# A change to a kernel

A Trainium2 kernel in raw Bass. Each change is traced through the code before it is run; then its result is given, and at the end why.

## The inputs

From the reference program:

~~~python
D_MODEL = 1024
BATCH = 1
SEQ = 256
DEPTH = 1
D_CONV = D_MODEL
CONV_WIDTH = 3
N_HEADS = 16
HEAD_DIM = 64
D_ATTN = N_HEADS * HEAD_DIM
ATTN_PATTERNS = ((128, 1), (512, 4), (2048, 16))
QB = 128
IN_COLS = 4 * D_CONV + 4 * D_ATTN + 2 * D_MODEL
EPS = 1e-6
DEPTH_2 = 2
N_MEM = 256
MAIN_W = 3 * D_MODEL // 4
N_HEADS_2 = MAIN_W // HEAD_DIM
MEM_HEADS = 4
MEM_W = D_MODEL - MAIN_W
MEM_HEAD_DIM = MEM_W // MEM_HEADS
MIX_W = MAIN_W + MEM_W
NSA_KV_HEADS = 1
NSA_KV_W = NSA_KV_HEADS * HEAD_DIM
CMP_LEN = 32
CMP_STRIDE = 16
CMP_HIDDEN = 4 * HEAD_DIM
SLC_BLOCK = 64
SLC_TOPK = 16
WINDOW = 512
NSA_Q_CHUNK = 64
FORCE_SCORE = 1.0e4
MOBA_BLOCK = 256
MOBA_TOPK = 3
MOBA_Q_CHUNK = 8
REL_BUCKETS = 32
REL_MAX_DIST = 128
D_FF = 2816
CONV_W = 3
N_A = DEPTH_2 // 2
N_B = DEPTH_2 - N_A
ALPHA = (2.0 * DEPTH_2) ** 0.25
BETA = (8.0 * DEPTH_2) ** -0.25
LN_EPS = 1e-5
NEG_INF = -1e30
TINY = 1e-30
A_IN = sum(A_IN_SIZES)
B_IN_SIZES = (MAIN_W, MEM_W)
B_IN = sum(B_IN_SIZES)
def setup_inputs(seed=0):
    out = dict(first_inputs(seed))
    for name, value in second_inputs(seed + 1).items():
        if name != "x":
            out[name + "_2"] = value
    return out
def setup_inputs(seed=0):
    import zlib
    import numpy as np
    out = dict(_drawn_inputs(seed))
    spreads = {}
    factors = {'norm_g': 3.77,
     'b_merge': 8.0,
     'final_g': 2.834,
     'a_cmp_pe_k_2': 8.0,
     'a_cmp_w1_k_2': 3.04,
     'a_cmp_w2_k_2': 3.168,
     'a_cmp_pe_v_2': 5.93,
     'a_w_mem_kv_2': 2.859,
     'b_w_mem_kv_2': 2.878,
     'ffn_conv_b_2': 8.0}
    for name, (base, spread) in spreads.items():
        noise = np.random.default_rng([zlib.crc32(name.encode()), seed]).standard_normal(out[name].shape)
        drawn = base * np.exp(spread * noise) if base else spread * noise
        out[name] = jnp.asarray(drawn.astype(out[name].dtype))
    for name, factor in factors.items():
        out[name] = (out[name] * factor).astype(out[name].dtype)
    return out
~~~

## The kernel

This version passes the check below. Parts that the changes do not touch are left out, as marked.

~~~python
from contextlib import ExitStack
import numpy as np
import concourse.bass as bass
from concourse import mybir
F32 = mybir.dt.float32
F32R = mybir.dt.float32r
BF16 = mybir.dt.bfloat16
ALU = mybir.AluOpType
ACT = mybir.ActivationFunctionType
AX = mybir.AxisListType
P = 128
T = 256
NT = T // P
D = 1024
KT = D // P
DH = 64
PAIRS1 = 8
PAIRS2 = 6
NCMP = 15
CMP_STRIDE, CMP_LEN = 16, 32
CMP = 16
FT = 2816 // P
EPS_RMS, EPS_LN = 1e-6, 1e-5
ALPHA = 4.0 ** 0.25
# ... lines 25 to 29 left out
CAUSAL = P + T
RING = 3
PER1 = 9
B_FIRST = KT
B_MIX = B_FIRST + PAIRS1 * PER1
B_KM0 = B_MIX + 3 * KT
# ... lines 36 to 39 left out
B_KM = B_ROWS0 + KT
B_FFN0 = B_KM + 2
B_VM = B_FFN0 + 3 * FT
B_MOBA = B_VM + 2
B_QK = B_MOBA + PAIRS2
B_ROWS1 = B_QK + 2 * PAIRS2 + 2
B_FFN1 = B_ROWS1 + KT
N_BLOCKS = B_FFN1 + 3 * FT
# ... lines 48 to 50 left out
FETCHED = {nm: (0, 1, 2, 3, 4, 5) if nm in ("n0", "n3") else (4, 5, 0, 1, 2, 3)
           for nm in ("n0", "n1", "n2", "n3", "n4")}
WARM_SETUP = 12
WARM_START = 5
SPLIT = 192
WARM_PAIR = 6
WARM_SCORES = 4
def cmp_block(n):
# ... lines 59 to 68 stand in the diff
    m = (b - B_DEEP) % DEEP
    return RING + m if m < RING else (B_DEEP + m) % RING
def loads_of(b):
    if b < B_DEEP:
        return b // RING + 1
    earlier = len(range(home_of(b), B_DEEP, RING)) if home_of(b) < RING else 0
    return earlier + (b - B_DEEP) // DEEP + 1
def loads_per(b, blocks):
    return blocks // (RING if b < B_DEEP else DEEP)
class Chain:
    def __init__(self, engine, sem, per=0):
        self.engine, self.sem, self.per, self.n, self.i = engine, sem, per, 0, 0
    def begin(self, i):
        self.i, self.n = i, 0
    def link(self, instruction):
        self.n += 1
        instruction.then_inc(self.sem, 1)
        self.engine.wait_ge(self.sem, self.i * self.per + self.n if self.per else self.n)
    def end(self):
        assert self.n == self.per, self.n
def build_program(nc, a):
    ctx = ExitStack()
    with ctx:
# ... lines 92 to 99 left out
        raw = [sb(f"raw{n}", [P, KT, P]) for n in range(RING)]
        wh = [sb(f"wh{n}", [P, KT, P], F32R) for n in range(RING)]
        wl = [sb(f"wl{n}", [P, KT, P], F32R) for n in range(RING)]
# ... lines 103 to 110 left out
        mixh = sb("mixh", [P, 2, KT, T], F32R)
        mixl = sb("mixl", [P, 2, KT, T], F32R)
        gates = sb("gates", [P, 2, KT, T])
# ... lines 114 to 150 left out
        t_dg = sb("t_dg", [P, 4, T])
        t_d, t_e, t_f, t_g = [t_dg[:, n, :] for n in range(4)]
# ... lines 153 to 156 left out
        convf = sb("convf", [P, 2, FT, 4])
        half = sb("half", [P, 1])
        xf = pt[:, :, :, :].rearrange("p b a (s t) -> p (b a s) t", s=2)
        blk = pt[:, 0, 0, :].rearrange("p (s l n) -> p s l n", s=2, l=16)
        onehot = sc[0:33, 0, 0, :]
# ... lines 162 to 168 stand in the diff
        sq = pr[:, 0, :, :].rearrange("p h c -> p (h c)")
        landed = [sem(f"landed{n}") for n in range(DEEP)]
        split_h, split_l, used = sem("split_h"), sem("split_l"), sem("used")
# ... lines 172 to 179 left out
        S = {}
# ... lines 181 to 194 left out
        def norm_wait(engine, nm, what, count):
            before = norms.index(nm) - first_norm.get(what, 0)
            engine.wait_ge(S[nm, what], before * per_norm[what] + count)
        for ph in ("p1", "p3", "p5", "pm3", "pm5"):
            for what in ("s", "max", "exp", "prob", "turned", "pt_act", "pt_dve", "o", "oh", "ol"):
                S[ph, what] = sem(f"{ph}_{what}")
        for ph in ("p1", "p3", "p5"):
# ... lines 202 to 205 left out
        for ph in ("p2", "f0", "f1"):
# ... lines 207 to 217 left out
        def _(sp):
# ... lines 219 to 221 left out
            for t in range(NT):
                sp.dma_start(x_tok[:, t, :], a["x"][0, t * P:(t + 1) * P, :]).then_inc(x_in[t], 16)
            sp.dma_start(gbt[:, :, :], a["gains_t"]).then_inc(gains_in, 16)
            for b in range(RING):
                load(b, slot_of(b))
            sp.dma_start(convw[:, :, :], a["conv_t"]).then_inc(consts_in, 16)
            sp.dma_start(bm[:, :, :], a["b_merge_t"]).then_inc(consts_in, 16)
            sp.dma_start(onehot[:, :], a["distance_hot"]).then_inc(consts_in, 16)
            sp.dma_start(relb[0:32, :], a["rel_bias_2"]).then_inc(consts_in, 16)
            sp.dma_start(convf[:, :, :, :], a["conv_f_t"]).then_inc(consts_in, 16)
            sp.dma_start(pe_kv[:, :, :], a["pe_t"]).then_inc(consts_in, 16)
            sp.dma_start(w2[:, :, :, :], a["w2_t"]).then_inc(consts_in, 16)
            with sp.Fori(1, B_DEEP // RING) as i:
                for n in range(RING):
                    sp.wait_ge(split_l, i * RING + (n - RING + 1))
                    load(i * RING + n, n)
# ... lines 238 to 245 stand in the diff
            count = (N_BLOCKS - B_DEEP) // DEEP
            with sp.Fori(1, count) as i:
                for n in range(DEEP):
                    b = B_DEEP + n
                    sp.wait_ge(split_l, i * DEEP + (b - DEEP + 1))
                    load(i * DEEP + b, home_of(b))
            for b in range(B_DEEP + count * DEEP, N_BLOCKS):
                sp.wait_ge(split_l, b - DEEP + 1)
                load(b, home_of(b))
            for t in range(NT):
                norm_wait(sp, "n5", "z", 2 * t + 2)
                sp.dma_start(a["out"][0, t * P:(t + 1) * P, :], x_tok[:, t, :]).then_inc(out_done, 16)
            sp.wait_ge(out_done, 16 * NT)
        @block.gpsimd
        def _(pool):
# ... lines 261 to 300 left out
            def relative(ph, i, per):
                if i > 0:
                    pool.wait_ge(S[ph, "max"], i * per)
# ... lines 304 to 327 left out
            norm_wait(pool, "n1", "x", 2)
            load_gb(a["ln1_g_2"][0], a["ln1_b_2"][0])
            for nm, g, b, row in (("n2", "ln2_g_2", "ln2_b_2", 0),
                                  ("n3", "ln1_g_2", "ln1_b_2", 1),
                                  ("n4", "ln2_g_2", "ln2_b_2", 1)):
                for t in range(NT):
                    rstd(nm, t, EPS_LN)
                if nm == "n3":
# ... lines 336 to 341 left out
                rstd("n5", t, EPS_LN)
# ... lines 343 to 358 stand in the diff
                    if t:
                        norm_wait(act, nm, "var", t)
                    act.activation(sq[:, :], z[:, t, :], ACT.Square,
                                   bias=st[:, 4 + t:5 + t] if centred else 0.0,
                                   accum_out=st[:, 6 + t:7 + t]).then_inc(S[nm, "var"], 1)
                    if t == 0 and soon is not None:
                        refill(0, soon)
            def norm_high(nm, g, b):
                shift = [0.0 if b is None else gbt[:, b, k:k + 1] for k in range(KT)]
# ... lines 368 to 388 left out
            def raw_high(k):
# ... lines 390 to 393 left out
                act.activation(xh[:, k, :], xf[:, k, :], ACT.Copy).then_inc(S["n0", "xh"], 1)
# ... lines 395 to 408 left out
            act.activation(t_d[:, :], bank[0][:, 0:T], ACT.Copy).then_inc(spread_s, 1)
            act.wait_ge(consts_in, 16 * 7)
            act.activation(bmh[:, :, :], bm[:, :, :], ACT.Copy, scale=0.5).then_inc(ach, 1)
            chain.n += 1
            act.wait_ge(ach, chain.n)
            def scaled_high(k):
                act.wait_ge(used, k + 1)
                act.wait_ge(p1_xm, k + 1)
                act.activation(xh[:, k, :], xf[:, k, :], ACT.Copy).then_inc(p1_xh, 1)
# ... lines 418 to 425 left out
            def first(i):
                def made(p):
                    act.wait_ge(used, i * PER1 + (B_FIRST + p + 1))
# ... lines 429 to 435 left out
                act.activation(k_s[:, :], bank[1][:, 0:T], ACT.Copy).then_inc(S["p1", "free_act"], 1)
                again(1)
                made(2)
                act.activation(t_a[:, :], bank[2][:, 0:T], ACT.Copy).then_inc(S["p1", "free_act"], 1)
# ... lines 440 to 473 left out
            def merge(i, buf=0):
                act.wait_ge(S["p2", "m"], i + 1)
                act.activation(mh[:, buf, :], t_c[:, :], ACT.Copy, scale=0.5).then_inc(S["p2", "mh"], 1)
            for j in range(KT // 2):
                b = 6 * j + B_MIX - (j > 0)
                refill(0, b)
                refill(0, b + 1)
# ... lines 481 to 490 stand in the diff
                    act.wait_ge(mem_in, 16)
                if j < 2:
                    part = slice(j * KT // 2, (j + 1) * KT // 2)
                    act.activation(memh[:, part, :], memf[:, part, :], ACT.Copy).then_inc(mem_h, 1)
            def refills(b0, n):
                for b in range(b0, b0 + n):
                    refill(0, b)
            def memory_keys(b):
# ... lines 499 to 510 stand in the diff
            def o_high(ph, i, j, b):
                act.wait_ge(S[ph, "o"], i + 1)
                act.activation(oh[:, bass.ds(j, 1), :], bank[b][:, 0:T].unsqueeze(1), ACT.Copy
# ... lines 514 to 518 left out
            def finish(ph, r0):
                if ph == "pm3":
                    pt_evac(ph, 1, pt[:, 0, 0, :], bank[2][:, :])
                refill(0, r0)
                refill(0, r0 + 1)
                if ph != "pm3":
                    pt_evac(ph, 1, pt[:, 0, 0, :], bank[2][:, :])
                refill(0, r0 + 2)
                o_high(ph, 0, PAIRS2, 2)
                memory_exps(ph, 1)
                refill(0, r0 + 3)
# ... lines 530 to 539 stand in the diff
            act.activation(kw2[0:DH, :], bank[1][DH:P, 0:T], ACT.Copy).then_inc(S["p3", "free_act"], 1)
            act.activation(kw2[DH:P, :], bank[1][DH:P, 0:T], ACT.Copy).then_inc(S["p3", "free_act"], 1)
            act.wait_ge(S["p3", "blk"], 1)
            act.activation(blkh[:, :, :, :], blk[:, :, :, :], ACT.Copy).then_inc(S["p3", "blkh"], 1)
# ... lines 544 to 548 left out
            def queries(i):
                n = QUERY_BLOCK[i]
                act.wait_ge(used, pair_at(n) + 1)
# ... lines 552 to 566 left out
            act.activation(ks2[0:DH, 0:CMP], bank[3][0:DH, 128:144], ACT.Copy).then_inc(S["p3", "cmp"], 1)
            act.activation(ks2[DH:P, 0:CMP], bank[3][0:DH, 128:144], ACT.Copy).then_inc(S["p3", "cmp"], 1)
# ... lines 569 to 590 left out
            def nsa(i):
# ... lines 592 to 605 left out
                else:
                    memory_exps("pm3", 0)
                if i + 4 < PAIRS2:
                    queries(i + 4)
                elif i < 4:
                    refill(0, pair_at(6 + i))
                o_high("p3", i, i, 7)
# ... lines 613 to 624 stand in the diff
                                   bias=convf[:, layer, bass.ds(i, 1), 3], scale=convf[:, layer, bass.ds(i, 1), 2]
                                   ).then_inc(S[ph, "base"], 1)
                def gelu(i):
                    act.wait_ge(S[ph, "free_a"], i + 1)
                    act.activation(t_b[:, :], t_a[:, :], ACT.Gelu_apprx_tanh).then_inc(S[ph, "g"], 1)
                def high(i, c):
                    act.wait_ge(S[ph, "m"], i + 1)
                    act.activation(mh[:, c, :], t_c[:, :], ACT.Copy).then_inc(S[ph, "mh"], 1)
                def products(j):
                    first = isinstance(j, int) and j == 0
                    b = b0 if first else b0 - 1
                    act.wait_ge(used, j * 6 + (b + 1))
# ... lines 637 to 641 left out
                    act.wait_ge(used, j * 6 + (b + 3))
                    base(j * 2 + 1, 1)
# ... lines 644 to 653 stand in the diff
                with act.Fori(1, FT // 2 - 1) as j:
# ... lines 655 to 668 stand in the diff
            refill(0, B_QK - 1)
            def moba(i):
                b = B_QK + 2 * i
                act.wait_ge(used, b + 1)
                act.activation(q_s[:, :], bank[0][:, 0:T], ACT.Copy, scale=-0.125
                               ).then_inc(S["p5", "free_act"], 1)
                refill(0, b)
                act.wait_ge(used, b + 2)
                act.activation(k_s[:, :], bank[1][:, 0:T], ACT.Copy).then_inc(S["p5", "free_act"], 1)
# ... lines 678 to 688 left out
            for n in range(2):
                act.wait_ge(used, b + 1 + n)
                act.activation(qall[:, PAIRS2 + n, :], bank[n][:, 0:T], ACT.Copy, scale=-0.125
# ... lines 692 to 694 left out
            pt_evac("p5", 2 * PAIRS2 - 1, pt[:, 0, 0, 0:CAUSAL], bank[5][:, 0:CAUSAL])
            refill(0, b + 1)
# ... lines 697 to 723 stand in the diff
                    else:
                        norm_wait(dve, nm, "turned", k // 2 * 2 + 2)
                    ps = turned_x(nm, k)
                    if b is None:
                        dve.tensor_scalar(xf[:, k, :], ps, gbt[:, g, k:k + 1], None, ALU.mult
                                          ).then_inc(S[nm, "xf"], 1)
                    else:
                        dve.tensor_scalar(xf[:, k, :], ps, gbt[:, g, k:k + 1], gbt[:, b, k:k + 1],
                                          ALU.mult, ALU.add).then_inc(S[nm, "xf"], 1)
                def low_of(k):
                    if k < 6:
                        norm_wait(dve, nm, "xf", FETCHED[nm].index(k) + 1)
                    else:
                        norm_wait(dve, nm, "xf_act", k - 5)
                    norm_wait(dve, nm, "xh", k + 1)
# ... lines 739 to 748 stand in the diff
                    low_of(0)
                    for k in FETCHED[nm][4:]:
                        fetch(k)
# ... lines 752 to 757 stand in the diff
                if x_from:
                    norm_wait(dve, x_from, "x", 2)
# ... lines 760 to 775 left out
                else:
                    ins.then_inc(S[nm, "sum"], 1)
                norm_wait(dve, nm, "half", 2)
                chain.link(add_up(1, slice(0, D // 2), 2))
                dve.wait_ge(used, last_block + 1)
# ... lines 781 to 784 left out
                else:
                    ins.then_inc(S[nm, "sum"], 1)
# ... lines 787 to 800 left out
                for t in range(NT):
                    norm_wait(dve, nm, "rstd", t + 1)
                    norm_wait(dve, nm, "mean" if centred else "sum", t + 1)
# ... lines 804 to 816 left out
            def gained(nm, t):
                dve.wait_ge(gb_in, 16 + 32 * (norms.index(nm) - 1))
                return dve.tensor_tensor(x_tok[:, t, :], z[:, t, :], gb[:, 0, :], ALU.mult)
# ... lines 820 to 822 left out
            def tail_step(nm, n):
                if n % 2 == 0:
                    gained(nm, n // 2).then_inc(S[nm, "off"], 1)
                else:
                    shifted(nm, n // 2)
# ... lines 828 to 971 left out
            def part_c(i, b, c):
                dve.wait_ge(used, b)
                if i == 0:
                    dve.wait_ge(S["p1", "free_act"], 5 * PAIRS1 + 5)
                dve.scalar_tensor_tensor(out=t_a[:, :].unsqueeze(1), in0=gates[:, 0, bass.ds(i, 1), :], scalar=1.0,
                                         in1=bank[2 * c][:, 0:T].unsqueeze(1), op0=ALU.add, op1=ALU.mult
                                         ).then_inc(S["p2", "free_a"], 1)
            def part_a(i, b, c):
                dve.wait_ge(used, b)
# ... lines 981 to 984 left out
                dve.wait_ge(S["p2", "free_a"], i + 1)
                c2.link(dve.tensor_tensor(t_c[:, :], t_a[:, :], t_b[:, :], ALU.add))
                c2.end()
                dve.sem_inc(S["p2", "m"], 1)
            def part_low(i, c):
                dve.wait_ge(S["p2", "mh"], i + 1)
                dve.scalar_tensor_tensor(out=ml[:, c, :], in0=t_c[:, :], scalar=0.5, in1=mh[:, c, :].bitcast(F32),
                                         op0=ALU.mult, op1=ALU.subtract).then_inc(S["p2", "ml"], 1)
            for j in range(KT // 2):
# ... lines 994 to 998 left out
                part_low(2 * j, 0)
                part_c(2 * j + 1, b + 3, 1)
# ... lines 1001 to 1017 stand in the diff
                    dve.tensor_reduce(mx[:, 2 * h:2 * h + 2],
# ... lines 1019 to 1024 left out
                    scale_probs(ph, 0, h, rden, causal=False)
            def finish(ph, r0):
# ... lines 1027 to 1058 stand in the diff
            dve.wait_ge(used, b + 1)
            chain.link(dve.memset(blk[:, :, :, :], 0.0))
            for s in range(2):
                for par in range(2):
                    src = bank[0][s * DH:(s + 1) * DH, 0:T].rearrange("p (n l) -> p l n", l=16)
                    for lo in range(2):
                        dst = blk[par * DH:(par + 1) * DH, s, 8 * lo:8 * lo + 8, 0:NCMP]
                        taps = pe_kv[par * DH:(par + 1) * DH, s, 8 * lo:8 * lo + 8].unsqueeze(2)
                        ins = dve.tensor_tensor(dst, src[:, par:16:2, lo:lo + NCMP],
                                                taps.to_broadcast([DH, 8, NCMP]), ALU.add)
# ... lines 1069 to 1075 stand in the diff
            refill(0, b + 2)
            dve.wait_ge(used, b + 4)
# ... lines 1078 to 1085 left out
            def filler(i):
                n = FILL_BLOCK[i]
                bk = bank[PAIR_BANK[n]]
                dve.wait_ge(used, pair_at(n) + 1)
                if i < 2:
                    dve.tensor_scalar(qall[:, PAIRS2 + i, :], bk[:, 0:T], -0.125, None, ALU.mult
                                      ).then_inc(S["p3", "fill"], 1)
                elif i == 3:
                    dve.tensor_copy(vm[:, :, :], bk[:, :].rearrange("p (t c) -> p t c", t=NT)
                                    ).then_inc(S["p3", "fill"], 1)
# ... lines 1096 to 1133 left out
            for n in range(4):
                refill(0, cmp_block(2 * n))
                if n == 3:
                    dve.wait_ge(used, cmp_block(2 * n + 1) + 1)
# ... lines 1138 to 1151 left out
            def nsa(i):
# ... lines 1153 to 1184 left out
                else:
                    memory_softmax("pm3", 0)
# ... lines 1187 to 1189 left out
                    memory_probs("pm3", 0)
                if i + 4 < PAIRS2:
                    refill(0, pair_at(QUERY_BLOCK[i + 4]))
                elif i < 4:
                    filler(i)
                o_low("p3", i, i, 7)
# ... lines 1196 to 1202 stand in the diff
                cf = Chain(dve, dchf[layer], 1)
                def taps(i, c):
# ... lines 1205 to 1209 left out
                    dve.scalar_tensor_tensor(out=t_a[:, 2:T], in0=bank[2 * c][:, 0:T - 2],
                                             scalar=convf[:, layer, bass.ds(i, 1), 0], in1=t_a[:, 2:T],
                                             op0=ALU.mult, op1=ALU.add).then_inc(S[ph, "free_a"], 1)
                    cf.end()
                def gated(i, b, c):
                    dve.wait_ge(used, b)
# ... lines 1216 to 1221 left out
                def products(j):
                    fixed = isinstance(j, int)
                    b = b0 if fixed and j == 0 else b0 - 1
                    for c in range(2):
                        i = j * 2 + c
                        taps(i, c)
# ... lines 1228 to 1236 stand in the diff
                            tail_step(nm, 2 * j + c)
                for j in range(2):
                    products(j)
                with dve.Fori(2, FT // 2 - 1) as j:
# ... lines 1241 to 1249 stand in the diff
            dve.tensor_copy(v_both[:, 0, 0:512], bank[5][:, :]).then_inc(v_up[1], 1)
            dve.tensor_copy(v_both[:, :, 512:PAIRS2 * P], bank[7][:, :].rearrange("p (t c) -> p t c", t=NT)
                            ).then_inc(v_up[1], 1)
# ... lines 1253 to 1277 left out
            refill(0, B_ROWS1 - 1)
# ... lines 1279 to 1287 stand in the diff
        def _(pe):
            def stationary(slot, out, mov_h, mov_l, k0=0, k1=KT, split=0, made=None):
                for k in range(k0, k1):
                    if made is not None:
                        made(k)
                    if split and k == 0:
                        pe.matmul(out[:, 0:split], wh[slot][:, k, :], mov_h(k)[:, 0:split], start=True, stop=False)
                        pe.matmul(out[:, split:T], wh[slot][:, k, :], mov_h(k)[:, split:T], start=False, stop=False)
                    else:
                        pe.matmul(out, wh[slot][:, k, :], mov_h(k), start=k == 0, stop=False)
                    pe.matmul(out, wh[slot][:, k, :], mov_l(k), start=False, stop=False)
                    last = pe.matmul(out, wl[slot][:, k, :], mov_h(k), start=False, stop=k == KT - 1)
                if k1 == KT:
                    last.then_inc(used, 1)
            def two_stationary(b, nm):
# ... lines 1303 to 1309 left out
                for k in range(KT):
                    x_ready(nm)(k)
                    for n in range(2):
                        last = pe.matmul(bank[n][:, 0:T], wh[slot_of(b + n)][:, k, :], xl[:, k, :],
                                         start=False, stop=k == KT - 1)
                        if k == KT - 1:
                            last.then_inc(used, 1)
            def wide(slot, part, bk, sh, sl, tiles=(0, 1)):
                for t in tiles:
                    out = bk[:, t * T:(t + 1) * T]
                    for j in range(KT // 2):
# ... lines 1321 to 1326 left out
                        last = pe.matmul(out, tl, hw, start=False, stop=k == KT - 1 and t == NT - 1)
                if tiles[-1] == NT - 1:
                    last.then_inc(used, 1)
            def x_rows(nm, slot, parts, out, n_first=False):
# ... lines 1331 to 1338 left out
                for k, j, t, n in parts:
                    x_ready(nm)(k)
                    last = pe.matmul(out(t, n)[:, :], xl[:, k, t * P:(t + 1) * P], part(wh, j, n),
                                     start=False, stop=k == KT - 1)
                last.then_inc(used, 1)
# ... lines 1344 to 1348 left out
            def row_tile(slot, th, tl, t, start, stop, bank7_read=None, bank_full=None):
                for n in range(2):
# ... lines 1351 to 1357 left out
                    last = pe.matmul(out, tl[:, t * P:(t + 1) * P], hw, start=False, stop=stop)
                    if bank_full is not None and n == 0:
                        last.then_inc(bank_full, 1)
                return last
            def row(slot, th, tl, start, stop, bank7_read=None):
                for t in range(NT):
                    last = row_tile(slot, th, tl, t, start, stop, bank7_read)
                last.then_inc(used, 1)
            def last_rows(b, first, second, half, first_made=(), second_made=()):
# ... lines 1367 to 1373 left out
                row_tile(slot_of(b + 1), *second, 0, False, True).then_inc(half, 1)
                row_tile(slot_of(b), *first, 1, False, False).then_inc(used, 1)
                row_tile(slot_of(b + 1), *second, 1, False, True, bank_full=half).then_inc(used, 1)
# ... lines 1377 to 1389 left out
            def scores(outs, q, k, s, lead=0):
                for t in range(NT):
                    cols = slice(s384(t).start + lead * t, s384(t).stop + lead * (t + 1))
                    for h in range(2):
                        r = slice(h * DH, (h + 1) * DH)
                        last = pe.matmul(outs[h][:, cols], q[r, t * P:(t + 1) * P], k[r, 0:lead + (t + 1) * P],
# ... lines 1396 to 1398 left out
            def turn_p(out, p, s):
                for c in range(3):
                    last = pe.transpose(out[:, c * P:(c + 1) * P], p[:, c * P:(c + 1) * P], ident[:, :])
# ... lines 1402 to 1423 left out
            def value_rows(k):
# ... lines 1425 to 1427 left out
                pe.wait_ge(split_h, k + 1)
# ... lines 1429 to 1435 left out
                for th, _, _, lw, bk in parts:
                    last = pe.matmul(bk[:, :], th, lw, start=False, stop=k == KT - 1)
                last.then_inc(used, 1)
            for k in range(KT):
                value_rows(k)
                if k == 0:
                    norm_wait(pe, "n0", "z", 4)
                    norm_wait(pe, "n0", "xf", 2)
                    for t in range(NT):
                        last = pe.matmul(bank[0][:, t * P:(t + 1) * P], t_b[:, 0:P], t_c[:, t * P:(t + 1) * P],
                                         start=True, stop=True)
                    last.then_inc(spread, 1)
# ... lines 1448 to 1453 left out
            def first(i, made=None):
# ... lines 1455 to 1457 left out
                for p, (kind, free, per, count) in enumerate(plan):
                    ready(i * PER1 + (B_FIRST + p + 1))
                    pe.wait_ge(free, i * per + count)
# ... lines 1461 to 1480 left out
            def mix(which, slot, bk, split=0):
                stationary(slot, bk[:, 0:T], lambda k: mixh[:, which, k, :], lambda k: mixl[:, which, k, :],
                           split=split)
            def batches(ph, b0, count, column, half):
                def column_free(i, n):
                    if n > 1:
                        pe.wait_ge(S[ph, "free_a" if n == 2 else "m"], i)
                def row_made(b, i, c, start=False):
                    ready(b)
                    pe.wait_ge(S[ph, "ml"], i + 1)
                    row(slot_of(b0 + (4 if start else 4 - c)), mh[:, c, :], ml[:, c, :], start, False)
                def four(j):
# ... lines 1493 to 1499 stand in the diff
                    row_made(j * 6 + (b0 + 4), j * 2 - 1, 1)
                    row_made(j * 6 + (b0 + 5), j * 2, 0)
                four(count // 2 - 1)
                row_made(b0 + 3 * count - 2, count - 3, 1)
                last_rows(b0 + 3 * count - 2, (mh[:, 0, :], ml[:, 0, :]), (mh[:, 1, :], ml[:, 1, :]), half,
                          ((S[ph, "ml"], count - 1),), ((S[ph, "ml"], count),))
# ... lines 1506 to 1534 left out
            def compress(n):
# ... lines 1536 to 1539 left out
                for j in range(4):
# ... lines 1541 to 1545 left out
                    last = pe.matmul(out, blkl[:, s, l2, :], hw, start=False, stop=l2 == 15)
                last.then_inc(used, 1)
# ... lines 1548 to 1561 left out
            for s in range(2):
                for hf in range(2):
                    n = 2 * s + hf
                    last = pe.transpose(bank[3][:, n * 16:(n + 1) * 16], hid_rows[:, n * P:(n + 1) * P],
                                        ident[0:16, 0:16])
            last.then_inc(S["p3", "hid_in"], 1)
# ... lines 1568 to 1573 left out
            for hf in range(2):
                last = pe.matmul(bank[3][0:16, 192:256], hid[:, 1, hf, :], w2[:, 1, hf, :],
                                 start=hf == 0, stop=hf == 1)
            last.then_inc(S["p3", "w2"], 1)
# ... lines 1578 to 1600 left out
            def memory_scores(ph, j):
                for t in range(NT):
                    for h in range(2):
                        r = slice(h * DH, (h + 1) * DH)
                        last = pe.matmul(bank[h][:, t * T:(t + 1) * T],
# ... lines 1606 to 1609 left out
            def nsa(i):
# ... lines 1611 to 1637 left out
                for t in range(NT):
                    last = pe.transpose(bank[4 + t][0:32 + NCMP, CAUSAL:],
# ... lines 1640 to 1645 left out
                for h in range(2):
                    r = slice(32 * h, 32 * h + NCMP)
                    last = pe.matmul(bank[7][h * DH:(h + 1) * DH, 0:T], vc[r, :], ptc[r, :], start=False, stop=True)
# ... lines 1649 to 1651 left out
            def memory_turn(ph, j):
                for h in range(2):
                    pe.wait_ge(S[ph, "prob"], 4 * j + 2 * h + 2)
                    for kk in range(NT):
                        for t in range(NT):
                            last = pe.transpose(bank[2 + h][:, (kk * NT + t) * P:(kk * NT + t + 1) * P],
                                                pr[:, 0, h, t * T + kk * P:t * T + (kk + 1) * P], ident[:, :])
                    last.then_inc(S[ph, "turned"], 1)
            def memory_out(ph, j):
                for h in range(2):
# ... lines 1662 to 1664 left out
                    for kk in range(NT):
                        last = pe.matmul(bank[2][h * DH:(h + 1) * DH, 0:T],
# ... lines 1667 to 1723 left out
            def moba_out(i):
# ... lines 1725 to 1728 left out
                for h in range(2):
                    last = pv(h, values(i, h), pt[:, 0, h, :], True, True)
# ... lines 1731 to 1766 left out
def _stream(v):
# ... lines 1768 to 1807 left out
    fill = [_columns(aw, qm), _columns(aw, qm + P)] + wide(kv_a[:, T:2 * T])
# ... lines 1809 to 1811 left out
        add(fill[FILL_BLOCK.index(n)] if n in FILL_BLOCK else _columns(aw, QUERY_BLOCK.index(n) * P))
# ... lines 1813 to 1838 left out
def _alibi():
    delta = P + np.arange(P)[:, None] - np.arange(T)[None, :]
    count = ((delta <= 128).astype(np.float64) + (delta % 4 == 0) + (delta % 16 == 0))
# ... lines 1842 to 1897 left out
~~~

## The check

Each version is built for the chip and then run in the instruction-level simulator with its race detector on. The run must end, and the outputs must be finite and agree with the reference within bounds. A version can fail by a data race, a semaphore race, a deadlock, NaN or inf, wrong values, a read of memory that it has not written, or a refusal by the build. The simulator fills memory that was never written with NaN and refuses most reads of bytes that still belong to an earlier tile. The race detector takes semaphore waits and drains, with what follows from them, as order. Queue order serves between TensorE's matmuls and transposes, except in the row-tile case below; on another engine it does not order a compute instruction's write after an earlier compute instruction's read, whatever the distance. It also counts as data races, when nothing orders them, two engines on one PSUM bank and 32-partition quadrant, reads included; two matmuls from different row tiles of one tiling mode into one bank and quadrant; and two Pool instructions in which different Q7 cores both read or both write the same 16 partitions, the cores being counted from each operand's start partition. A wait on an engine's compute instruction covers its earlier compute instructions. Most reads of SBUF or PSUM bytes last written under another tensor's name are refused, padding included.

## Change 1, to the kernel above

~~~diff
--- before.py
+++ after.py
@@ -59,10 +59,20 @@
     return B_CMP + n + n // 2
 def pair_at(n):
     return B_CMP + 3 * n + 2 if n < CMP_BLOCKS // 2 else B_CMP + CMP_BLOCKS + n
+EXTRA = {b + n: RING + n for b, count in ((B_KM0, 3), (B_KM, 2), (B_VM, 2), (B_FFN1, 2)) for n in range(count)}
 def slot_of(b):
-    return b % RING
+    if b in EXTRA:
+        return EXTRA[b]
+    return (b - sum(e < b for e in EXTRA)) % RING
+def used_before(b):
+    if b in EXTRA:
+        return B_KM0 - 3
+    before = b - RING
+    while sum(n not in EXTRA for n in range(before, b)) < RING:
+        before -= 1
+    return before + 1
 DEEP = 6
-B_DEEP = B_KM0 + 1
+B_DEEP = B_KM0
 def home_of(b):
     if b < B_DEEP:
         return b % RING
@@ -162,7 +172,10 @@
         relf = sc[0:2 * PAIRS2, 1, 0, :]
         hid_rows = sc[0:16, 1, 1, :]
         raw += [a4.rearrange("p a (b c) -> p (a b) c", c=P) for a4 in
-                (gates[:, 0, 0:4, :], gates[:, 0, 4:8, :], t_dg[:, :, :])]
+                (gates[:, 0, 0:4, :], t_dg[:, :, :], gates[:, 0, 4:8, :])]
+        spare = [(1, 0), (1, 4), (0, 0)]
+        wh += [mixh[:, c, k:k + 4, :].rearrange("p a (b c) -> p (a b) c", c=P) for c, k in spare]
+        wl += [mixl[:, c, k:k + 4, :].rearrange("p a (b c) -> p (a b) c", c=P) for c, k in spare]
         prs = [pr, memf[:, :, :].rearrange("p (b h s) t -> p b h (s t)", b=2, h=2)]
         v_all = z
         v_both = memf[:, :, :].rearrange("p (t s) c -> p t (s c)", t=NT)
@@ -238,8 +251,11 @@
             for b in range(B_DEEP // RING * RING, B_DEEP):
                 sp.wait_ge(split_l, b - RING + 1)
                 load(b, home_of(b))
-            sp.wait_ge(S["p2", "m"], KT)
             for b in range(B_DEEP, B_DEEP + DEEP):
+                if b == B_DEEP:
+                    sp.wait_ge(S["p2", "free_a"], KT // 2)
+                if b == B_DEEP + 2:
+                    sp.wait_ge(S["p2", "free_a"], KT)
                 if b >= B_DEEP + RING:
                     sp.wait_ge(split_l, b - DEEP + 1)
                 load(b, home_of(b))
@@ -343,16 +359,19 @@
         @block.scalar
         def _(act):
             chain = Chain(act, ach)
-            def make_high(b, more=0):
+            def make_high(b, more=0, slot=None):
                 act.wait_ge(landed[home_of(b)], (loads_of(b) + more) * 16)
-                act.activation(wh[slot_of(b)][:, :, :], raw[home_of(b)][:, :, :], ACT.Copy).then_inc(split_h, 1)
+                act.activation(wh[slot_of(b) if slot is None else slot][:, :, :], raw[home_of(b)][:, :, :], ACT.Copy).then_inc(split_h, 1)
             def refill(i, b, per=RING):
                 if isinstance(i, int):
                     i, b = 0, b + per * i
                     if b + RING >= N_BLOCKS:
                         return
+                    act.wait_ge(used, used_before(b + RING))
+                    make_high(b + RING)
+                    return
                 act.wait_ge(used, i * per + (b + 1))
-                make_high(b + RING, i * loads_per(b + RING, per))
+                make_high(b + RING, i * loads_per(b + RING, per), slot_of(b + RING + per))
             def norm_var(nm, centred, soon=None):
                 for t in range(NT):
                     norm_wait(act, nm, "mean" if centred else "sum", t + 1)
@@ -481,10 +500,14 @@
                 merge(2 * j, 0)
                 refill(0, b + 2)
                 refill(0, b + 3)
+                last = j == KT // 2 - 1
+                if last:
+                    refill(0, b + 4)
                 if j:
                     act.wait_ge(used, b + 5)
                 merge(2 * j + 1, 1)
-                refill(0, b + 4)
+                if not last:
+                    refill(0, b + 4)
                 if 0 < j < KT // 2 - 1:
                     refill(0, b + 5)
                 if j == 0:
@@ -499,12 +522,11 @@
                 act.wait_ge(used, b + 2)
                 for n in range(2):
                     act.activation(km[:, n, :], bank[2 + n][:, 0:T], ACT.Copy).then_inc(kv_free, 1)
-            norm_var("n1", False, B_KM0 - 2)
-            refill(0, B_KM0 - 1)
-            refill(0, B_KM0)
+            refill(0, B_KM0 - 2)
+            norm_var("n1", False, B_KM0 - 1)
+            refills(B_KM0, 3)
             norm_high("n1", 1, None)
             memory_keys(B_KM0)
-            refill(0, B_KM0 + 1)
             def pt_evac(ph, want, dst, src):
                 act.wait_ge(S[ph, "turned"], want)
                 act.activation(dst, src, ACT.Copy).then_inc(S[ph, "pt_act"], 1)
@@ -530,10 +552,10 @@
                 refill(0, r0 + 4)
                 pt_evac(ph, 3, pt[:, 0, 0, :], bank[2][:, :])
                 refill(0, r0 + 5)
+                refill(0, r0 + 6)
                 o_high(ph, 1, PAIRS2 + 1, 2)
+                refill(0, r0 + 7)
             b = B_NSA
-            act.wait_ge(used, b + 1)
-            refill(0, b)
             act.wait_ge(used, b + 2)
             act.activation(ks2[0:DH, CMP:], bank[1][0:DH, 0:T], ACT.Copy).then_inc(S["p3", "free_act"], 1)
             act.activation(ks2[DH:P, CMP:], bank[1][0:DH, 0:T], ACT.Copy).then_inc(S["p3", "free_act"], 1)
@@ -613,12 +635,10 @@
             for i in range(PAIRS2):
                 nsa(i)
             finish("pm3", B_ROWS0)
-            norm_var("n2", True, B_KM - 2)
-            refill(0, B_KM - 1)
-            refill(0, B_KM)
+            norm_var("n2", True, B_KM)
+            refill(0, B_KM + 1)
             norm_high("n2", 2, 3)
             memory_keys(B_KM)
-            refill(0, B_KM + 1)
             def ffn(ph, layer, b0):
                 def base(i, c):
                     act.activation(t_a[:, :], bank[2 * c][:, 0:T], ACT.Identity,
@@ -644,10 +664,14 @@
                     refill(j, b + 2, 6)
                     gelu(j * 2 + 1)
                     refill(j, b + 3, 6)
+                    last = isinstance(j, int) and j == FT // 2 - 1
+                    if last:
+                        refill(j, b + 4, 6)
                     if not first:
                         act.wait_ge(used, j * 6 + (b + 5))
                     high(j * 2 + 1, 1)
-                    refill(j, b + 4, 6)
+                    if not last:
+                        refill(j, b + 4, 6)
                     if not isinstance(j, int):
                         refill(j, b + 5, 6)
                 products(0)
@@ -655,14 +679,13 @@
                     products(j)
                 products(FT // 2 - 1)
             ffn("f0", 0, B_FFN0)
-            norm_var("n3", True, B_VM - 2)
-            refill(0, B_VM - 1)
-            refill(0, B_VM)
+            refills(B_VM - 2, 2)
+            norm_var("n3", True, B_VM)
+            refill(0, B_VM + 1)
             norm_high("n3", 4, 5)
             act.wait_ge(used, B_VM + 2)
             act.activation(vm[:, :, :], bank[3][:, :].rearrange("p (t c) -> p t c", t=NT), ACT.Copy
                            ).then_inc(kv_free, 1)
-            refill(0, B_VM + 1)
             refills(B_MOBA, PAIRS2 - 1)
             act.wait_ge(used, B_QK)
             act.activation(v_both[:, 1, 0:512], bank[6][:, :], ACT.Copy).then_inc(v_up[1], 1)
@@ -697,27 +720,29 @@
             o_high("p5", PAIRS2 - 1, PAIRS2 - 1, 7)
             memory_exps("pm5", 0)
             finish("pm5", B_ROWS1)
-            norm_var("n4", True, B_FFN1 - 2)
-            refill(0, B_FFN1 - 1)
+            norm_var("n4", True)
             norm_high("n4", 6, 7)
             ffn("f1", 1, B_FFN1)
             norm_var("n5", True)
         @block.vector
         def _(dve):
             chain = Chain(dve, dch)
-            def make_low(b, more=0):
+            def make_low(b, more=0, slot=None):
+                slot = slot_of(b) if slot is None else slot
                 dve.wait_ge(split_h, more + (b + 1))
-                dve.tensor_tensor(wl[slot_of(b)][:, :, :], raw[home_of(b)][:, :, :],
-                                  wh[slot_of(b)][:, :, :].bitcast(F32), ALU.subtract).then_inc(split_l, 1)
+                dve.tensor_tensor(wl[slot][:, :, :], raw[home_of(b)][:, :, :],
+                                  wh[slot][:, :, :].bitcast(F32), ALU.subtract).then_inc(split_l, 1)
             def refill(i, b, per=RING):
                 if isinstance(i, int):
                     i, b = 0, b + per * i
                     if b + RING >= N_BLOCKS:
                         return
-                make_low(b + RING, i * per)
+                    make_low(b + RING)
+                    return
+                make_low(b + RING, i * per, slot_of(b + RING + per))
             def low(dst, src, high, s):
                 dve.tensor_tensor(dst, src, high, ALU.subtract).then_inc(s, 1)
-            def norm_x(nm, g, b, between=None):
+            def norm_x(nm, g, b, between={}):
                 def fetch(k):
                     if nm in ("n0", "n3") or k < 4:
                         norm_wait(dve, nm, "xh", k // 2 * 2 + 2)
@@ -739,10 +764,10 @@
                     low(xl[:, k, :], xf[:, k, :], xh[:, k, :].bitcast(F32), S[nm, "xl"])
                 if nm in ("n0", "n3"):
                     for k in FETCHED[nm]:
+                        if k in between:
+                            refill(0, between[k])
                         fetch(k)
                         low_of(k)
-                        if k == 0 and between is not None:
-                            between()
                 else:
                     for k in FETCHED[nm][:4]:
                         fetch(k)
@@ -752,6 +777,8 @@
                     for k in range(1, 6):
                         low_of(k)
                 for k in (6, 7):
+                    if k in between:
+                        refill(0, between[k])
                     low_of(k)
             def norm_sum(nm, last_block, alpha, centred, x_from, fill=(), soon=None):
                 fill = list(fill)
@@ -1001,17 +1028,23 @@
                 refill(0, b + 2)
                 part_a(2 * j + 1, b + 4, 1)
                 refill(0, b + 3)
-                part_low(2 * j + 1, 1)
-                refill(0, b + 4)
+                if j == KT // 2 - 1:
+                    refill(0, b + 4)
+                    part_low(2 * j + 1, 1)
+                else:
+                    part_low(2 * j + 1, 1)
+                    refill(0, b + 4)
                 if 0 < j < KT // 2 - 1:
                     refill(0, b + 5)
                 if 0 < j < 3:
                     part = slice((j - 1) * KT // 2, j * KT // 2)
                     dve.wait_ge(mem_h, j)
                     low(meml[:, part, :], memf[:, part, :], memh[:, part, :].bitcast(F32), mem_l)
-            norm_sum("n1", B_KM0 - 1, 1.0, False, None, fill=[B_KM0 - 1, B_KM0], soon=B_KM0 - 2)
+            refill(0, B_KM0 - 2)
+            norm_sum("n1", B_KM0 - 1, 1.0, False, None, fill=[B_KM0], soon=B_KM0 - 1)
             norm_x("n1", 1, None)
             refill(0, B_KM0 + 1)
+            refill(0, B_KM0 + 2)
             def memory_softmax(ph, j):
                 for h in range(2):
                     dve.wait_ge(S[ph, "s"], 2 * j + h + 1)
@@ -1027,32 +1060,32 @@
                 def transposed(j):
                     dve.wait_ge(S[ph, "turned"], 2 * j + 2)
                     dve.tensor_copy(pt[:, 0, 1, :], bank[3][:, :]).then_inc(S[ph, "pt_dve"], 1)
+                def residual(n):
+                    if ph != "pm3":
+                        tail_step("n3", n)
+                    elif n in (1, 2):
+                        gained("n1", n - 1).then_inc(S["n1", "x"], 1)
                 if ph == "pm3":
                     transposed(0)
+                residual(0)
                 refill(0, r0)
                 refill(0, r0 + 1)
                 if ph != "pm3":
                     transposed(0)
-                    tail_step("n3", 0)
+                residual(1)
                 refill(0, r0 + 2)
                 o_low(ph, 0, PAIRS2, 2)
                 memory_softmax(ph, 1)
+                residual(2)
                 memory_probs(ph, 1)
                 refill(0, r0 + 3)
-                if ph != "pm3":
-                    tail_step("n3", 1)
+                residual(3)
                 refill(0, r0 + 4)
                 transposed(1)
-                if ph == "pm3":
-                    gained("n1", 0).then_inc(S["n1", "x"], 1)
-                else:
-                    tail_step("n3", 2)
                 refill(0, r0 + 5)
+                refill(0, r0 + 6)
                 o_low(ph, 1, PAIRS2 + 1, 2)
-                if ph == "pm3":
-                    gained("n1", 1).then_inc(S["n1", "x"], 1)
-                else:
-                    tail_step("n3", 3)
+                refill(0, r0 + 7)
             for n in range(2):
                 dve.memset(prc[n][:, :, :, :], 0.0).then_inc(prc_clear, 1)
             b = B_NSA
@@ -1069,7 +1102,6 @@
                         if (s, par, lo) != (1, 1, 1):
                             ins.then_inc(S["p3", "parts"], 1)
             ins.then_inc(S["p3", "blk"], 1)
-            refill(0, b)
             dve.wait_ge(S["p3", "blkh"], 1)
             low(blkl[:, :, :, :], blk[:, :, :, :], blkh[:, :, :, :].bitcast(F32), S["p3", "blkl"])
             refill(0, b + 1)
@@ -1196,7 +1228,7 @@
             for i in range(PAIRS2):
                 nsa(i)
             finish("pm3", B_ROWS0)
-            norm_sum("n2", B_KM - 1, ALPHA, True, "n1", fill=[B_KM - 1, B_KM], soon=B_KM - 2)
+            norm_sum("n2", B_KM - 1, ALPHA, True, "n1", soon=B_KM)
             norm_x("n2", 2, 3)
             refill(0, B_KM + 1)
             def ffn(ph, layer, b0, nm):
@@ -1228,9 +1260,13 @@
                         refill(j, b + 2 * c, 6)
                         gated(i, j * 6 + (b + 2 * c + 2), c)
                         refill(j, b + 2 * c + 1, 6)
+                        last = c and fixed and j == FT // 2 - 1
+                        if last:
+                            refill(j, b + 4, 6)
                         gated_low(i, c)
+                        if c and not last:
+                            refill(j, b + 4, 6)
                         if c:
-                            refill(j, b + 4, 6)
                             if not fixed or 0 < j < FT // 2 - 1:
                                 refill(j, b + 5, 6)
                         if fixed and j < 2:
@@ -1241,9 +1277,9 @@
                     products(j)
                 products(FT // 2 - 1)
             ffn("f0", 0, B_FFN0, "n2")
-            norm_sum("n3", B_VM - 1, ALPHA, True, "n2", fill=[B_VM - 1, B_VM], soon=B_VM - 2)
-            norm_x("n3", 4, 5)
-            refill(0, B_VM + 1)
+            refill(0, B_VM - 2)
+            norm_sum("n3", B_VM - 1, ALPHA, True, "n2", soon=B_VM - 1)
+            norm_x("n3", 4, 5, {2: B_VM, 4: B_VM + 1})
             for n in range(PAIRS2 - 1):
                 refill(0, B_MOBA + n)
             dve.wait_ge(used, B_QK)
@@ -1279,9 +1315,8 @@
             o_low("p5", PAIRS2 - 1, PAIRS2 - 1, 7)
             memory_probs("pm5", 0)
             finish("pm5", B_ROWS1)
-            norm_sum("n4", B_FFN1 - 1, ALPHA, True, "n3", soon=B_FFN1 - 2)
+            norm_sum("n4", B_FFN1 - 1, ALPHA, True, "n3")
             norm_x("n4", 6, 7)
-            refill(0, B_FFN1 - 1)
             ffn("f1", 1, B_FFN1, "n4")
             norm_sum("n5", N_BLOCKS - 1, ALPHA, True, "n4")
         @block.tensor
@@ -1493,7 +1528,7 @@
                     for n in range(4):
                         ready(j * 6 + (b0 + n))
                         column_free(j * 2, n)
-                        column(n, slot_of(b0 - 1 + n), SPLIT if n == 0 else 0)
+                        column(n, slot_of(b0 + 5 + n), SPLIT if n == 0 else 0)
                 row_made(b0 + 5, 0, 0, True)
                 with pe.Fori(1, count // 2 - 1) as j:
                     four(j)
~~~

### Trace

1. Hunks in order.
- Slots: `EXTRA` sends two or three blocks to slots 3 to 5; new `slot_of`, `used_before`; `B_DEEP` becomes B_KM0.
- `raw[4]` and `raw[5]` swap; `wh`/`wl` 3..5 become views of mixh/mixl.
- SP gates the deep loads on p2 `free_a` 4 and 8 instead of `m` 8.
- ACT and DVE `refill`: static calls wait `used_before`, dynamic calls name `slot_of(b + RING + per)`.
- `norm_x` takes a dict `between`.
- Refills move in p2, n1, finish, B_NSA, n2, the FFN tails, n3 and n4. The residual steps move inside DVE `finish`.
- PE `column` uses `slot_of(b0 + 5 + n)`.

2. Numbers. B_FIRST=8, B_MIX=80, B_KM0=104. EXTRA holds 104, 105, 106 in slots 3, 4, 5, then B_KM, B_VM and B_FFN1 pairs in 3, 4. Homes: 104→raw3, 105→raw4, 106→raw5, 107→raw2 (107%3), 108→raw0, 109→raw1. Before that 101→2, 102→0, 103→1. Load 107 waits split_l 102, which is block 101 in raw2. `loads_of(107)` = 34 earlier loads (2..101) + 1. The SP Fori now covers 3..101 and the remainder loop does 102 and 103. Consistent.

3. Are the raw aliases free? Raw3 is gates[:,0,0:4]. `part_c(i)` reads `gates[:, 0, bass.ds(i, 1), :]` and increments `free_a` once, so 4 means i=0..3 are read. Raw5 is gates 4:8 and waits 8. Raw4 is t_dg and loads at 4, under the in-order wait. Printed p2 code uses t_a, t_b and t_c; `part_c(0)` waits `S["p1","free_act"]` for ACT's use. Lines 981 to 984 are left out, so t_dg inside `part_a` is not visible; nothing printed reads it there.

4. Is mixh free when block 104 is written? The last columns of p2 are 97..100; rows are 101, 102, 103. `used_before(104)` is 101, which says blocks 0..100 are finished, hence every printed column read of mixh and mixl. DVE writes wl[3] behind `split_h`, which follows ACT's wait. Shape: [P,4,256] viewed "p (a b) c" gives [P,8,128] F32R, as in the old slots. TensorE reads SBUF, and ACT and DVE may write it.

5. `used_before(B_KM)` also yields 101. Could the write to slot 3 overtake PE's read of block 104? ACT has by then waited for block B_KM-1's predecessor, `used` ≥ B_KM-3, far above 105, and waits stay in queue order. The same holds for B_VM and B_FFN1. That closes the reuse.

6. Ordinary slots across an extra. Block 107: slot (107-3)%3=2; used_before walks 104→101 and returns 102; block 101 sat in slot 2. 108→103, 109→104, 110→108 (block 107, slot 2). B_KM+2: returns B_KM-2, guarding B_KM-3; the slots are (B_KM+2-5) and (B_KM-3-3), congruent mod 3. B_KM+3 guards B_KM-2. B_VM+2 guards B_VM-3 likewise.

7. Dynamic slots. FFN j=1 makes block 6+b+n+3 with b=b0-1, and names `slot_of(b + n + 3 + 6)`: exact at j=1, and plus 6 per trip keeps it, with no extra inside. The old `slot_of(b+RING)` could have fallen on an extra for B_FFN1. `home_of(b+RING)` repeats each 6 too. PE columns at trip j take block 6j+b0-1+n; j=1 gives b0+5+n, matching. Rows: `slot_of(b0 + 4 - c)` names b0+3 or b0+4, above both B_FFN1 extras. P1 with per=9 stays below 104.

8. Make order, where a gap would hang `split_h`. ACT j=3, b=97: 100..104; then 105; norm_var 106; `refills(B_KM0, 3)` 107..109. DVE: 100..104; 105; soon 106; fill 107; then 108, 109. The dropped `refill(0, b)` at B_NSA is this third one provided B_NSA=106, whose definition is left out (lines 36 to 39). ACT's dropped `used, b+1` is covered by the next wait `b+2`.

9. Cycle in p2's tail? ACT makes 104 before `merge(7,1)`, needing used 101 and load 104 (free_a 4). DVE does `part_a(7)` then low 103, low 104, then `part_low(7)`, which waits mh. ACT's merge waits `m` 8, already given, and used 102: row block 101 needs ml 6 and split_l 102, both earlier. No cycle. Load 106 needs part_c(7), and DVE reaches that before low 105.

10. finish: refills r0..r0+7 on both engines make r0+3..r0+10. ACT's r0+6 precedes `o_high(...,1,...)` and DVE's precedes `o_low`, so the pairs meet. r0+7 waits for block r0+5, which does not need the last head. n2: soon B_KM makes B_KM+3, then +4, on both. f0 tail: b+4 = B_VM-3 makes B_VM; then B_VM+1, +2, norm_var +3, +4 on ACT; DVE +1, soon +2, then k=2 gives +3 and k=4 gives +4. ACT makes those before `norm_high`, so DVE inside `norm_x` does not wait on itself. n4: finish already makes B_FFN1+2; products(0) starts at +3. No skips.

11. Residual moves. For pm3, `gained("n1", 0)` and `(1)` occur once each, giving x=2, which `norm_sum("n2")` waits for. They read z and gb, with `gb_in` waited. For pm5, tail steps 0..3 keep order. The printed code between the old and new places does not touch x_tok or z.

12. `norm_x` changed its argument type. Printed calls n1, n2 and n4 give none and n3 gives a dict. A callable in left-out lines would make `k in between` fail, but nothing printed shows one. `norm_sum` without fill or soon occurs already for n5, and soon alone for the old n4.

13. Are mixh and mixl used under other names later? Lines 114 to 150 are left out. Slot 5 (mixh[:,0,0:4]) serves only block 106, early; later blocks use index 1 only. Nothing printed conflicts.

14. Weighing: no fault found. The riskiest new access is ACT's write of block 104 into mixh, closed by `act.wait_ge(used, used_before(b + RING))` with 101. The remaining doubt is the unseen aliases and B_NSA. The forecast is a pass.

Verdict before the run: it passes the check (chance of passing: 80 in 100).

### Result

The version passed the check. It also gave the right result on a Trainium2 chip.

## Why change 1 passed

A near version deadlocked:

~~~text
DeadlockException: Deadlock detected!
simulate(): machine quiescent with 22 timeline(s) still parked — deadlock:
  Core 0: ACT waits for PE, PE waits for ACT.
  The program has branches, so an instruction said to be still to come may never run.
  Core 0: ACT is stuck at I-1269 (EventSemaphore, just before kernel.py:364): used (Sem108) is 206 and must be >= 207. PE I-6476 (Matmult, kernel.py:1376) would add 1, but comes 15 instruc
~~~

From that version to this one:

~~~diff
--- before.py
+++ after.py
@@ -682,10 +682,10 @@
             refills(B_VM - 2, 2)
             norm_var("n3", True, B_VM)
-            refills(B_VM + 1, 2)
+            refill(0, B_VM + 1)
             norm_high("n3", 4, 5)
             act.wait_ge(used, B_VM + 2)
             act.activation(vm[:, :, :], bank[3][:, :].rearrange("p (t c) -> p t c", t=NT), ACT.Copy
                            ).then_inc(kv_free, 1)
-            refills(B_MOBA + 1, PAIRS2 - 2)
+            refills(B_MOBA, PAIRS2 - 1)
             act.wait_ge(used, B_QK)
             act.activation(v_both[:, 1, 0:512], bank[6][:, :], ACT.Copy).then_inc(v_up[1], 1)
@@ -1280,6 +1280,6 @@
             refill(0, B_VM - 2)
             norm_sum("n3", B_VM - 1, ALPHA, True, "n2", soon=B_VM - 1)
-            norm_x("n3", 4, 5, {2: B_VM, 4: B_VM + 1, 6: B_MOBA})
-            for n in range(1, PAIRS2 - 1):
+            norm_x("n3", 4, 5, {2: B_VM, 4: B_VM + 1})
+            for n in range(PAIRS2 - 1):
                 refill(0, B_MOBA + n)
             dve.wait_ge(used, B_QK)
~~~

The easiest place to break is ACT's last refill before `norm_high("n3", 4, 5)`. In the passing version `refill(0, B_VM + 1)` makes block B_VM+4. `used_before` steps over both extras and returns B_VM, so ACT waits only for block B_VM-1, the last row block of f0.

The near version ran `refills(B_VM + 1, 2)` there. Its second call is B_MOBA = B_VM+2 and makes B_VM+5. The range B_VM+2..B_VM+4 holds three non-extra blocks, so the wait is `used` ≥ B_VM+3, the completion of the first MOBA block. The message shows ACT one short, 206 of 207, with a PE matmul still to come that would add 1. Likely this is that block in `x_rows`, whose `x_ready(nm)(k)` needs n3's x. ACT makes `xh` in `norm_high`, queued behind the wait. B_VM = 204 fits the message, but the constants that fix it are left out.

In the passing version `refills(B_MOBA, PAIRS2 - 1)` follows `norm_high`, and DVE's B_MOBA refill moved out of `norm_x`. The rule comes from code and message: a queued wait must not need work that depends on a later instruction of the same queue. This version also gave the right result on a chip.

The trace in hindsight. The forecast was right. Step 10 decided it for n3: it counted B_VM+3 and +4 on both engines and placed them before `norm_high`. It checked only the `split_h` pairing and never evaluated ACT's `used` wait there, which is B_VM.

Step 7 is false in "The old `slot_of(b+RING)` could have fallen on an extra for B_FFN1": with b at least b0-1, b+RING is at least b0+2, and the extras are b0 and b0+1. The old PE `slot_of(b0 - 1 + n)` would hit them at n=1 and 2. Step 1 is false for DVE: only ACT's static `refill` waits on `used_before`, while DVE's static `refill` calls `make_low`, which waits on `split_h`.

Steps 3, 8 and 13 rested partly on left-out lines (`part_a`, B_NSA, later mix aliases); the pass settles those for the simulator.

To carry over. When a refill moves ahead of a normalisation on the same engine, evaluate its slot-reuse wait, extras included, and check that the block it waits for does not itself need that normalisation's output.
